# Decoder layer: gated recurrence, matrix-memory heads, cross-attention and feed-forward

A Trainium2 kernel in Tile, and a series of changes to it. Each change is traced through the code, then its result is given.

The kernel runs 256 prompt tokens and 8 sample tokens through one layer as a list of `steps`, each a group of TensorE matmuls over split float32r weights most with an evacuation deferred in `pend`. Between steps, generators registered with `side` write the recurrent, head, state and attention work; a `yield STEP` ends a generator's turn, and flags such as `ml["scr"]` and `ml["nn"]` make other code wait for a generator while the kernel is being written. Most large SBUF tiles share tag `B` with 26 slots of 1088 words, and PSUM banks come from two tags of four. Dependencies between instructions follow the order in which they are written, so a reader written after its writer waits for it.

## The inputs

The reference program's inputs, by name, type and shape:

~~~text
x_prompt: float32 [1, 256, 2048]
x_sample: float32 [8, 1, 2048]
mem_prompt: float32 [1, 256, 2048]
state_rg_h: float32 [1, 8, 1024]
state_rg_conv: float32 [1, 8, 3, 1024]
state_ml_C: float32 [1, 8, 4, 128, 256]
state_ml_n: float32 [1, 8, 4, 128]
state_ml_m: float32 [1, 8, 4]
cache_mem_k: float32 [1, 8, 256, 4, 512]
cache_mem_v: float32 [1, 8, 256, 4, 512]
g_mix: float32 [1, 2048]
w_in: float32 [1, 2048, 5128]
conv_w: float32 [1, 4, 1024]
conv_b: float32 [1, 1024]
w_rg_a: float32 [1, 8, 128, 128]
b_rg_a: float32 [1, 1024]
w_rg_x: float32 [1, 8, 128, 128]
b_rg_x: float32 [1, 1024]
rg_lambda: float32 [1, 1024]
b_ml_i: float32 [1, 4]
b_ml_f: float32 [1, 4]
g_rg_out: float32 [1, 1024]
g_ml_out: float32 [1, 1024]
w_out: float32 [1, 2048, 2048]
g_xa: float32 [1, 2048]
g_mem: float32 [1, 2048]
w_xa_q: float32 [1, 2048, 2048]
w_xa_k: float32 [1, 2048, 2048]
w_xa_v: float32 [1, 2048, 2048]
w_xa_o: float32 [1, 2048, 2048]
g_ffn: float32 [1, 2048]
w_ffn_gate: float32 [1, 2048, 5632]
w_ffn_up: float32 [1, 2048, 5632]
w_ffn_down: float32 [1, 5632, 2048]
g_final: float32 [2048]
~~~

## The kernel

This version passes the check below. Parts that the changes do not touch are left out, as marked.

~~~python
from contextlib import ExitStack
import numpy as np
import concourse.bass as bass
import concourse.tile as tile
from concourse import mybir
from concourse._compat import with_exitstack
from concourse.masks import make_identity
F32 = mybir.dt.float32
F32R = mybir.dt.float32r
I32 = mybir.dt.int32
AF = mybir.ActivationFunctionType
OP = mybir.AluOpType
AX = mybir.AxisListType
P = 128
D = 2048
KC = D // P
T = 256
NS = 8
N = T + NS
RGB = 8
H = 4
DFF = 5632
FPARTS = (16, 16, 12)
EPS = 1e-6
SLOT = 1088
ROW = 264
LEAD = 48
XSCALE = 512.0 ** -0.5
KSCALE = 128.0 ** -0.5
_V = {}
# ... lines 31 to 36 left out
NV = _o
STEP = object()
TCKW = {"schedule_with_timeline_sim": True}
class Engine:
    def __init__(self, engine, price):
        self._engine, self._price, self.clock = engine, price, 0.0
# ... lines 43 to 64 left out
def price_pe(name, n, a, k):
    if name == "transpose" or a[1].dtype == F32R:
        return max(0.112, 0.0025 + n * 0.000443)
    return 2 * max(0.112, n * 0.00085)
@with_exitstack
def layer_kernel(ctx: ExitStack, tc, xT, memT, vec, wrg, w_in, w_out, w_q, w_k, w_v, w_o,
# ... lines 71 to 75 left out
    const = ctx.enter_context(tc.tile_pool(name="const", bufs=1))
    sb = ctx.enter_context(tc.tile_pool(name="sb", bufs=1))
    psm = ctx.enter_context(tc.tile_pool(name="psm", bufs=1, space=bass.MemoryType.PSUM))
    drm = ctx.enter_context(tc.tile_pool(name="drm", bufs=1, space=bass.MemoryType.DRAM))
    ctx.enter_context(tc.manual_schedule(engines={mybir.EngineType.SP}))
    uid = [0]
    def nm(s):
        uid[0] += 1
        return f"{s}_{uid[0]}"
    def view(t, shape, skip=0):
        v = t[:, skip: skip + int(np.prod(shape[1:]))]
        if len(shape) == 2:
# ... lines 88 to 91 left out
    def B(shape, dt=F32, skip=0):
        return view(sb.tile([P, SLOT], dt, tag="B", bufs=NB, name=nm("B")), shape, skip)
    def tmp(w=N, tag="t"):
        t = sb.tile([P, N], F32, tag=tag, bufs=NT if tag == "t" else NL, name=nm(tag))
        return t[:, :w]
    def ltmp(w=N):
        return tmp(w, "lt")
    class Arr:
        def __init__(self, nb, w=N, dt=F32, lead=0):
            self.t, self.nb, self.w, self.dt, self.lead = {}, nb, w, dt, lead
        def tile(self, q):
            if q not in self.t:
                self.t[q] = B([P, min(4, self.nb), self.w], self.dt, skip=self.lead * (q % 2))
            return self.t[q]
        def __call__(self, c):
            return self.tile(c // 4)[:, c % 4, :]
    class HL:
        def __init__(self, nb, w=N):
            self.h, self.l = Arr(nb, w, F32R, 32), Arr(nb, w, F32R, 32)
        def __call__(self, c):
            return self.h(c), self.l(c)
    class Side:
        def __init__(self):
            self.t = {}
# ... lines 116 to 120 left out
        def __call__(self, c):
            b = self.both(c)
            return b[:, :T], b[:, T:]
    NB, NT, NL, NFL = 26, 6, 3, 2
    SLACK = 0.5
    POOLC = (6, 7, 14, 15)
    fin = {}
    steps = []
    LD, LS = 3, 1
    GATES = 8
    RGAT = (37, 37, 37, 38, 38, 38, 39, 39)
# ... lines 132 to 143 left out
    def raw_half(i, h):
        raws[i, h] = sb.tile([P, 1024], F32, tag="raw", bufs=5, name=nm("raw"))
        return raws[i, h]
    def split_half(i, h, parts=1, then=None):
        if i >= len(steps):
            return
        cols = steps[i][1]
        lo, hi = h * 1024, min(cols, (h + 1) * 1024)
        w = sb.tile([P, 2 * SLOT], F32R, tag="W", bufs=4, name=nm("W"))
        nr = (hi - lo) // P
        rows = w[:, LEAD: LEAD + nr * ROW].rearrange("p (r x) -> p r x", x=ROW)
        raw = raws[i, h][:, : hi - lo].rearrange("p (r x) -> p r x", x=P)
        pieces = [slice(r, r + nr // parts) for r in range(0, nr, nr // parts)]
        fused = i == GATES
        with tc.high_priority():
            for k, r in enumerate(pieces):
                src, wh, low = raw[:, r, :], rows[:, r, 0:P], rows[:, r, P: 2 * P]
                if fused:
                    wh, low, src = wh[:, :, 0:64], wh[:, :, 64:P], src[:, :, 0:64]
                st["split"] = act.activation(wh, src, AF.Copy)
                st["low"] = dve.tensor_sub(low, src, wh)
                if then:
                    then(k)
        splits[i, h] = w
    class W:
        def __init__(self, i):
            self.i = i
        def __call__(self, c):
            w, o = splits[self.i, c // 8], LEAD + c % 8 * ROW
            return w[:, o: o + P], w[:, o + P: o + 2 * P]
        def wide(self, c):
            o = LEAD + c % 2 * 4 * ROW
            w = splits[self.i, c // 2][:, o: o + 4 * ROW].rearrange("p (r x) -> p r x", x=ROW)
            return w[:, :, 0:P], w[:, :, P: 2 * P]
    def mm3(ps, a, b, start, stop):
        ah, al = a
        bh, bl = b
        pe.matmul(ps, ah, bh, start=start, stop=False)
        pe.matmul(ps, ah, bl, start=False, stop=False)
        return pe.matmul(ps, al, bh, start=False, stop=stop)
    st = {}
    gens = []
    class Gen:
        def __init__(self, g, prio=0):
            self.g, self.done, self.prio = g, False, prio
        def run(self, go):
            while not self.done and go():
# ... lines 191 to 195 left out
                if y is STEP:
                    break
    def side(g, prio=0):
        x = Gen(g, prio)
        gens.append(x)
        gens.sort(key=lambda q: q.prio)
        return x
# ... lines 203 to 212 left out
    def finish(cond):
        for _ in range(10000):
            if cond():
                return
            drip(True)
            pump(1e12)
        raise RuntimeError("side work does not end")
    drips = []
    def later(*fs, after=0):
        k = [after, list(fs)]
        drips.append(k)
        return k
# ... lines 225 to 235 left out
    def bank(tag="mm"):
        return psm.tile([P, 512], F32, tag=tag, bufs=4, name=nm(tag))
    vecs = const.tile([P, NV], F32, name="vecs")
    act.dma_start(vecs[:, 0:16], vec[:, 0:16])
    ident = const.tile([P, P], F32, name="ident")
    make_identity(nc, ident)
    ones = const.tile([P, P], F32, name="ones")
    dve.memset(ones, 1.0)
    ones_r = const.tile([P, P], F32R, name="ones_r")
    dve.tensor_copy(ones_r, ones)
    ident_r = const.tile([4, H], F32R, name="ident_r")
    dve.tensor_copy(ident_r, ident[0:4, 0:H])
    warm_act = const.tile([P, 1], F32, name="warm_act")
# ... lines 249 to 254 left out
    mask = const.tile([P, P], F32, name="mask")
    pool_e.affine_select(out=mask, in_=ones, pattern=[[1, P]], compare_op=OP.is_ge, fill=0.0,
                         base=0, channel_multiplier=-1)
    def V(name, j=0, w=1):
        o = _V[name][0] + j
        return vecs[:, o: o + w]
    def ctile(w):
        t = sb.tile([P, 16], F32, tag="c", bufs=8, name=nm("c"))
        return t[:, :w]
    def rsqrt(v, y):
        w = v.shape[-1]
        i = ctile(w).bitcast(I32)
        dve.tensor_single_scalar(i, v.bitcast(I32), 1, op=OP.logical_shift_right)
        dve.tensor_scalar(y.bitcast(I32), i, -1.0, 1597463007.0, op0=OP.mult, op1=OP.add)
        t = ctile(w)
        for _ in range(3):
            dve.tensor_mul(t, y, y)
            dve.scalar_tensor_tensor(t, t, -0.5, v, op0=OP.mult, op1=OP.mult)
            dve.scalar_tensor_tensor(y, t, 1.5, y, op0=OP.add, op1=OP.mult)
    WIN = (0, P, N - P)
    def token_sums(ps, acc, o=0, step=1):
# ... lines 276 to 278 left out
        return i
    def spread(ps, c, n=N):
        for j in range(2 if n == T else 3):
            lo, hi = (j * P, j * P + P) if j < 2 else (T, N)
            i = pe.matmul(ps[:, lo:hi], c[j].to_broadcast([P, P]), ident[:, P - (hi - lo):], start=True, stop=True)
        return i
# ... lines 285 to 325 left out
    def split(h, l, x, g):
        act.activation(h, x, AF.Copy, scale=g)
        dve.scalar_tensor_tensor(l, x, g, h.bitcast(F32), op0=OP.mult, op1=OP.subtract)
    def rstd_fin(ps, sums):
        v, r, t = ctile(3), ctile(3), ctile(3)
        dve.tensor_scalar(v, ps[:, :3], 1.0 / D, EPS, op0=OP.mult, op1=OP.add)
# ... lines 332 to 343 left out
        fin["ps"] = ps
        ps = bank("ax")
        st["spread"] = spread(ps, cols)
        act.activation(rstd, ps[:, :N], AF.Copy)
    xres = const.tile([P, KC, N], F32, name="xres")
    acc_x = const.tile([P, N], F32, name="acc_x")
    rstd = const.tile([P, N], F32, name="rstd")
    xn = HL(KC)
    st["xn"] = xn
    rg = {"zn": 0}
    def rg_coef():
        c = const.tile([P, 2 * RGB], F32, name="rgc")
        lam = V("lam", 0, 8)
        n_ = tmp(8)
        dve.scalar_tensor_tensor(n_, lam, -1.0, lam, op0=OP.mult, op1=OP.min)
        e = tmp(8)
        act.activation(e, n_, AF.Exp)
# ... lines 361 to 366 left out
        dve.tensor_scalar(c[:, 8:], m, -16.0, None, op0=OP.mult)
        rg["c"] = c
    def log1p(out, e):
        w = e.shape[-1]
# ... lines 371 to 383 left out
    cpo = const.tile([P, RGB, 3], F32, name="cpo")
    cso = const.tile([P, RGB, NS, 3], F32, name="cso")
    hlast = const.tile([P, RGB, 1 + NS], F32, name="hlast")
    def evac_rgx(n):
        def f(ps):
            if "xr" not in rg:
                rg["xr"] = Arr(RGB)
            if ("zt", n // 3) not in rg:
                rg["zt", n // 3] = B([P, 3, 292])
            z = zi = rg["zt", n // 3][:, n % 3, :]
            dve.memset(zi[:, 0:3], 0.0)
            smp = zi[:, 259:291].rearrange("p (b j) -> p b j", j=4)
            hist = V("cst", n * 24, 24).rearrange("p (b j) -> p b j", j=3)
            act.activation(smp[:, :, 0:3], hist, AF.Copy)
            dve.tensor_mul(zi[:, 3:259], ps[:, :T], rstd[:, :T])
            dve.tensor_mul(smp[:, :, 3:4], ps[:, T:N].rearrange("p (b j) -> p b j", j=1),
                           rstd[:, T:N].rearrange("p (b j) -> p b j", j=1))
            rg["z", n] = z
            if n >= 4:
                rg["zn"] = n + 1
        return f
    def rg_conv(n):
        zi = rg.pop(("z", n))
        if n % 3 == 0:
            rg["t"] = B([P, 3, 292])
        t = rg["t"][:, n % 3, :]
        smp = zi[:, 259:291].rearrange("p (b j) -> p b j", j=4)
        act.activation(cpo[:, n, :], zi[:, 256:259], AF.Copy)
        act.activation(cso[:, n, :, :], smp[:, :, 1:4], AF.Copy)
        w = [V("cw", j * 8 + n) for j in range(4)]
        dve.tensor_scalar(t[:, :288], zi[:, 0:288], w[0], V("cb", n), op0=OP.mult, op1=OP.add)
        dve.scalar_tensor_tensor(t[:, :288], zi[:, 1:289], w[1], t[:, :288], op0=OP.mult, op1=OP.add)
        dve.scalar_tensor_tensor(t[:, :288], zi[:, 2:290], w[2], t[:, :288], op0=OP.mult, op1=OP.add)
        xr = rg["xr"](n)
        dve.scalar_tensor_tensor(xr[:, :T], zi[:, 3:259], w[3], t[:, :T], op0=OP.mult, op1=OP.add)
        ts = t[:, 259:291].rearrange("p (b j) -> p b j", j=4)
        dve.scalar_tensor_tensor(xr[:, T:N].rearrange("p (b j) -> p b j", j=1), smp[:, :, 3:4], w[3],
                                 ts[:, :, 0:1], op0=OP.mult, op1=OP.add)
    def rg_gen():
        wr = [B([P, 8, P]), B([P, 8, P])]
        for j in range(2):
            sp.dma_start(wr[j], wrg[:, j * 8: j * 8 + 8, :])
        yield STEP
        gw = {}
        for q in range(2):
            for j in range(2):
                gw[j, q] = B([P, 4, 2 * P], F32R, skip=48)
                src = wr[j][:, 4 * q: 4 * q + 4, :]
                act.activation(gw[j, q][:, :, 0:P], src, AF.Copy)
                dve.tensor_sub(gw[j, q][:, :, P:], src, gw[j, q][:, :, 0:P].bitcast(F32))
                yield 0.7
        r, ig = Arr(RGB), Arr(RGB)
        for n in range(RGB):
            while rg["zn"] <= n:
                yield STEP
            rg_conv(n)
            if n % 2 == 0:
                x2 = B([P, 4, N], F32R)
            xh, xl = x2[:, n % 2 * 2, :], x2[:, n % 2 * 2 + 1, :]
            act.activation(xh, rg["xr"](n), AF.Copy)
            dve.tensor_sub(xl, rg["xr"](n), xh.bitcast(F32))
            yield STEP
            for t, j, b in ((r, 0, "ba"), (ig, 1, "bx")):
                ps = bank("ax")
                w = gw[j, n // 4][:, n % 4, :]
                mm3(ps[:, :N], (w[:, 0:P], w[:, P:]), (xh, xl), True, True)
                last = act.activation(t(n), ps[:, :N], AF.Sigmoid, bias=V(b, n))
            yield 0.1
        yield STEP
        xr, c = rg["xr"], rg["c"]
        e2 = Arr(RGB)
        for q in range(2):
            for n in range(4 * q, 4 * q + 4):
                with tc.issue_after(last.ins):
                    act.activation(e2(n), r(n), AF.Exp, scale=c[:, 8 + n: 9 + n])
                    le = act.activation(r(n), r(n), AF.Exp, scale=c[:, n: n + 1])
            dve.tensor_scalar(e2.tile(q), e2.tile(q), 1.0, -1.0, op0=OP.min, op1=OP.add)
            dve.tensor_mul(ig.tile(q), ig.tile(q), xr.tile(q))
            yield 2.0
        rg["le"] = le
        while "emc" not in ml:
            yield STEP
        for q in range(2):
            with tc.issue_after(ml["emc"].ins):
                act.activation(e2.tile(q), e2.tile(q), AF.Sqrt, scale=-1.0)
            dve.tensor_mul(ig.tile(q), ig.tile(q), e2.tile(q))
            yield 1.2
        h = Arr(RGB)
        rg["h"] = h
        for n in range(RGB):
            dve.tensor_tensor_scan(h(n)[:, :T], r(n)[:, :T], ig(n)[:, :T], 0.0, op0=OP.mult, op1=OP.add)
            yield 0.6
        h0 = V("h0", 0, 64).rearrange("p (n b) -> p n b", b=NS)
        for q in range(2):
            hq, rq_, iq = (t.tile(q)[:, :, T:N] for t in (h, r, ig))
            dve.tensor_mul(hq, rq_, h0[:, 4 * q: 4 * q + 4, :])
            dve.tensor_add(hq, hq, iq)
            act.activation(hlast[:, 4 * q: 4 * q + 4, :], h.tile(q)[:, :, T - 1: N], AF.Copy)
        pool_e.dma_start(o_h, hlast)
        pool_e.dma_start(o_cp, cpo)
        pool_e.dma_start(o_cs, cso)
        yield 0.3
    acc_rg = const.tile([P, N], F32, name="acc_rg")
    def evac_rgg(n):
        def f(ps):
            z = tmp()
            dve.tensor_mul(z, ps[:, :N], rstd)
            act.activation(z, z, AF.Gelu_apprx_tanh)
            h = rg["h"](n)
            dve.tensor_mul(h, h, z)
            sumsq(acc_rg, h, n == 0)
            if n == RGB - 1:
                st["rgout"] = side(rg_out(), 0)
        return f
    def rg_out():
# ... lines 499 to 514 left out
    bcs = const.tile([P, H, 16], F32, name="bcs")
    def evac_if(ps):
        R = Arr(7)
# ... lines 518 to 528 left out
    mrow = const.tile([4, 1 + NS], F32, name="mrow")
    gcol = const.tile([P, 2, H], F32, name="gcol")
    emc = const.tile([P, 3 * H], F32, name="emc")
    den = const.tile([P, 3 * H], F32, name="den")
    def ml_gates():
        R = ml["R"]
# ... lines 535 to 542 left out
        dve.tensor_sub(lf, u, lf)
        one = ones[0:4, 0:1].to_broadcast([4, T])
        dve.tensor_tensor_scan(b[:, :T], one, lf[:, :T], 0.0, op0=OP.mult, op1=OP.add)
        dve.tensor_sub(g[:, :T], li[:, :T], b[:, :T])
# ... lines 547 to 559 left out
        dve.tensor_sub(x16[:, 8:16], li[:, s], b[:, s])
        pool_e.dma_start(o_m, mrow)
        yield 3.0
        while "le" not in rg:
            yield STEP
        with tc.issue_after(rg["le"].ins):
            act.activation(x16, x16, AF.Exp)
        yield STEP
        ps = bank("ax")
        i4 = ident[0:4, 0:4]
        for j in range(2):
            pe.transpose(ps[:, 64 + 4 * j: 68 + 4 * j], g[:, j * P: j * P + P], i4)
        for j, w0 in enumerate(WIN):
            pe.transpose(ps[:, 72 + 4 * j: 76 + 4 * j], b[:, w0: w0 + P], i4)
        for h in range(H):
            pe.matmul(ps[:, h * 16: h * 16 + 16], ident[0:4, h: h + 1].to_broadcast([4, P]), x16,
                      start=True, stop=True)
        act.activation(bcs, ps[:, 0:64].rearrange("p (h j) -> p h j", j=16), AF.Copy)
        act.activation(gcol, ps[:, 64:72].rearrange("p (j h) -> p j h", h=H), AF.Copy)
        ml["emc"] = act.activation(emc, ps[:, 72:84], AF.Exp, scale=-1.0)
        yield 0.1
    def evac_qk(j):
        def f(ps):
            if j == 0:
                ml["qk"] = Arr(8)
            if j < 4:
                dve.tensor_mul(ml["qk"](j), ps[:, :N], rstd)
            else:
                dve.scalar_tensor_tensor(ml["qk"](j), ps[:, :N], KSCALE, rstd, op0=OP.mult, op1=OP.mult)
            if j == 7:
                ml["sg"] = side(ml_sample(), 3)
                side(ml_prompt(), 1)
                side(ml_values(), 2)
                ml["pg"] = side(ml_heads(), 2)
        return f
    def evac_v(j):
        def f(ps):
            if j == 0:
                ml["v"] = Arr(8)
            dve.tensor_mul(ml["v"](j), ps[:, :N], rstd)
            ml["vn"] = j + 1
        return f
    hT = {}
    scr = drm.tile([64, P], F32, name="scr")
    def ml_prompt():
        qk = ml["qk"]
        xr = ltmp(64)
        for j in range(2):
            dve.tensor_copy(xr[:, 32 * (1 - j): 32 * (1 - j) + 32].rearrange("p (h b) -> p h b", b=NS),
                            qk.tile(j)[:, :, T:N])
        yield STEP
        ps = bank("ax")
        pe.transpose(ps[0:64, 0:P], xr, ident)
        rows = ltmp(128)
        act.activation(rows[0:64, :], ps[0:64, 0:P], AF.Copy)
        pool_e.dma_start(scr, rows[0:64, :])
        ml["scr"] = True
        kt = B([P, 2, H, P])
        for tb in range(2):
            ps = bank("ax")
            for h in range(H):
                pe.transpose(ps[:, h * P: h * P + P], qk(4 + h)[:, tb * P: tb * P + P], ident)
            act.activation(kt[:, tb].rearrange("p h d -> p (h d)"), ps, AF.Copy)
            yield STEP
        while "gates" not in ml or not ml["gates"].done:
            yield STEP
        mhl = ml["mhl"]
        for h in range(H):
            sel = ident_r[:, h: h + 1].to_broadcast([4, P])
            bc = bank("ax")
            pe.matmul(bc[:, :T], sel, mhl[:, 0], start=True, stop=False)
            pe.matmul(bc[:, :T], sel, mhl[:, 1], start=False, stop=True)
            sps = bank("ax")
            q, k = qk(h), qk(4 + h)
            pe.matmul(sps[:, 0:256], k[:, 0:P], q[:, 0:T], start=True, stop=True)
            pe.matmul(sps[:, 256:384], k[:, P:T], q[:, P:T], start=True, stop=True)
            w = B([P, 1024])
            E, Pm, kw = w[:, 0:384], w[:, 384:768], w[:, 768:1024]
            ml["w", h] = (Pm, kw, E[:, 0:P])
            yield STEP
            dve.tensor_scalar(E[:, 0:256], bc[:, 0:T], gcol[:, 0, h: h + 1], 0.0, op0=OP.add, op1=OP.min)
            dve.tensor_scalar(E[:, 256:384], bc[:, P:T], gcol[:, 1, h: h + 1], 0.0, op0=OP.add, op1=OP.min)
            act.activation(E, E, AF.Exp)
            dve.tensor_mul(E[:, 0:128], E[:, 0:128], mask)
            dve.tensor_mul(E[:, 256:384], E[:, 256:384], mask)
            dve.tensor_mul(Pm, sps[:, 0:384], E)
            dve.tensor_add(E[:, 0:P], Pm[:, P:T], Pm[:, 256:384])
            act.activation(kw[:, 0:P], kt[:, 0, h, :], AF.Copy, scale=E[:, 255:256])
            act.activation(kw[:, P:T], kt[:, 1, h, :], AF.Copy, scale=E[:, 383:384])
            yield 1.0
            ml["pn"], ml["pi", h] = h + 1, st["i"]
    def ml_values():
        vts = ml["vts"] = [B([P, 2, 2, 258]), B([P, 2, 2, 258])]
        for t in vts:
            dve.memset(t[:, :, :, 256:258], 1.0)
        for h in range(H):
            while ml.get("vn", 0) < 2 * h + 2:
                yield STEP
            ps = bank("ax")
            for tb in range(2):
                for vb in range(2):
                    o = (tb * 2 + vb) * P
                    pe.transpose(ps[:, o: o + P], ml["v"](2 * h + vb)[:, tb * P: tb * P + P], ident)
            vt = vts[h // 2][:, :, h % 2, :]
            ml["vt", h] = vt
            act.activation(vt[:, :, 0:256], ps.rearrange("p (t v) -> p t v", t=2), AF.Copy)
            ml["vtn"] = h + 1
            yield STEP
    kspill = drm.tile([P, H, T], F32, name="kspill")
    vspill = drm.tile([2, P, 4 * 258], F32, name="vspill")
    def ml_heads():
        hT["t"] = Arr(8)
        hh = hT["t"]
        one = ones[:, 0:1]
        for h in range(H):
            while min(ml.get("pn", 0), ml.get("vtn", 0)) <= h:
                yield STEP
            while st["i"] < ml["pi", h] + 3:
                yield STEP
            vt = ml["vt", h]
            Pm, kw, p2 = ml["w", h]
            nps = bank("ax")
            for vb in range(2):
                o = vb * T
                pe.matmul(nps[:, o: o + T], vt[:, 0, vb * P: vb * P + P], Pm[:, 0:256], start=True, stop=False)
                pe.matmul(nps[:, o + P: o + T], vt[:, 1, vb * P: vb * P + P], Pm[:, 256:384],
                          start=False, stop=True)
            sp.dma_start(kspill[:, h, :], kw)
            if h % 2:
                sp.dma_start(vspill[h // 2], ml["vts"][h // 2].rearrange("p t h v -> p (t h v)"))
            dps = bank("ax")[:, 0:2]
            pe.matmul(dps[:, 0:1], Pm[:, 0:P], one, start=True, stop=True)
            pe.matmul(dps[:, 1:2], p2, one, start=True, stop=True)
            for vb in range(2):
                act.activation(hh(2 * h + vb)[:, 0:T], nps[:, vb * T: vb * T + T], AF.Copy)
            act.activation(den[:, 3 * h: 3 * h + 2], dps, AF.Abs)
        yield STEP
    cn = {}
# ... lines 698 to 708 left out
        if tb == 1:
            act.activation(cn["o"][:, h, :], cn["ps"][:, 0:258], AF.Copy)
    def state_store(lo, hi):
        sp.dma_start(o_pc[:, lo:hi, :], cn["o"][:, lo:hi, :])
    snew = const.tile([P, H, NS], F32, name="snew")
    nums = const.tile([P, 8, NS], F32, name="nums")
    vds = const.tile([P, 2, 2, NS], F32, name="vds")
    def ml_sample():
        while not ml["gates"].done:
            yield STEP
        qk = ml["qk"]
        ks, qs = qk.tile(1)[:, :, T:N], qk.tile(0)[:, :, T:N]
        sc, Dg = bcs[:, :, 0:8], bcs[:, :, 8:16]
        def fetch(h, b4):
            C, kq = B([P, 4, 2, P]), B([P, 2, 4, P])
            pool_e.dma_start(C, c0T[h, :, b4 * 4: b4 * 4 + 4])
            for j in range(2):
                r0 = j * 32 + h * 8 + b4 * 4
                src = scr[r0: r0 + 4, :].rearrange("b d -> (b d)")
                pool_e.dma_start(kq[:, j].rearrange("p b d -> p (b d)"), src.partition_broadcast(P))
            return C, kq
        while "scr" not in ml:
            yield STEP
        ahead = fetch(0, 0)
        kd = ltmp(32).rearrange("p (h b) -> p h b", b=NS)
        dve.tensor_mul(kd, ks, Dg)
        n0 = V("n0", 0, 32).rearrange("p (h b) -> p h b", b=NS)
        dve.tensor_mul(snew, n0, sc)
        dve.tensor_add(snew, snew, kd)
        pool_e.dma_start(o_sn, snew)
        qn_ = ltmp(152)
        dve.memset(qn_[:, 0:120], 0.0)
        dve.tensor_mul(qn_[:, 120:152].rearrange("p (h b) -> p h b", b=NS), snew, qs)
        yield 0.6
        yield STEP
        ps = bank("ax")
        for h in range(H):
            pe.matmul(ps[:, h: h + 1], qn_[:, 8 * h: 8 * h + P], ones[:, 0:1], start=True, stop=True)
        yield STEP
        act.activation(den.rearrange("p (h j) -> p h j", j=3)[:, :, 2:3],
                       ps[:, 0:4].rearrange("p (h j) -> p h j", j=1), AF.Abs)
        yield STEP
        for h in range(H):
            while ml.get("vn", 0) < 2 * h + 2:
                yield STEP
            vd = vds[:, h % 2]
            dve.tensor_mul(vd, ml["v"].tile(h // 2)[:, h % 2 * 2: h % 2 * 2 + 2, T:N],
                           Dg[:, h: h + 1, :].to_broadcast([P, 2, NS]))
            for b4 in range(2):
                C, kq = ahead
                n = 2 * h + b4 + 1
                if n < 2 * H:
                    ahead = fetch(n // 2, n % 2)
                for bb in range(4):
                    b = b4 * 4 + bb
                    t2 = tmp(256).rearrange("p (v d) -> p v d", d=P)
                    for vb in range(2):
                        act.activation(t2[:, vb, :], kq[:, 0, bb, :], AF.Copy,
                                       scale=vd[:, vb, b: b + 1])
                    dve.scalar_tensor_tensor(C[:, bb], C[:, bb], sc[:, h, b: b + 1], t2, op0=OP.mult, op1=OP.add)
                    for vb in range(2):
                        dve.scalar_tensor_tensor(t2[:, 0, :], C[:, bb, vb, :], 1.0, kq[:, 1, bb, :], op0=OP.mult,
                                                 op1=OP.mult, accum_out=nums[:, 2 * h + vb, b: b + 1])
                    yield 0.8
                pool_e.dma_start(o_sc[h, :, b4 * 4: b4 * 4 + 4], C)
        yield 0.1
    def ml_norm():
        while not (ml["pg"].done and ml["sg"].done) or st["i"] < 33:
            yield STEP
        hh = hT["t"]
        a = B([P, H, N])
        for h in range(H):
            for vb in range(2):
                act.activation(hh(2 * h + vb)[:, T:N], nums[:, 2 * h + vb, :], AF.Copy)
            sumsq(a[:, h, :], hh(2 * h), True)
            sumsq(a[:, h, :], hh(2 * h + 1), False)
            yield 0.35
        yield STEP
        ps = bank("ax")
        r, v, f = ctile(12), ctile(12), ctile(12)
        def sums(h):
            i = token_sums(ps, a[:, h, :], 3 * h)
            if h == 0:
                dve.tensor_max(r.rearrange("p (h j) -> p j h", j=3), den.rearrange("p (h j) -> p j h", j=3),
                               emc.rearrange("p (j h) -> p j h", h=H))
                dve.reciprocal(r, r)
                dve.tensor_mul(v, r, r)
            if h == H - 1:
                dve.scalar_tensor_tensor(v, ps[:, 0:12], 1.0 / 256, v, op0=OP.mult, op1=OP.mult)
                dve.tensor_scalar(v, v, EPS, None, op0=OP.add)
                rsqrt(v, f)
                dve.tensor_mul(f, f, r)
            return i
        fp = bank("ax")
        hl = B([P, 2, N], F32R)[0:4]
        def turn():
            fj = f.rearrange("p (h j) -> p j h", j=3)
            for j, w0 in enumerate((0, P, T)):
                w = min(P, N - w0)
                i = pe.matmul(fp[0:4, w0: w0 + w], fj[:, j, :], ident[:, P - w:], start=True, stop=True)
            act.activation(hl[:, 0], fp[0:4, :N], AF.Copy)
            dve.tensor_sub(hl[:, 1], fp[0:4, :N], hl[:, 0].bitcast(F32))
            return i
        def scale(h):
            ps = bank("ax")
            sel = ident_r[:, h: h + 1].to_broadcast([4, P])
            for k in range(2):
                i = pe.matmul(ps[:, :N], sel, hl[:, k], start=k == 0, stop=k == 1)
            with tc.issue_after(st["low"].ins):
                for vb in range(2):
                    dve.tensor_mul(hh(2 * h + vb), hh(2 * h + vb), ps[:, :N])
            ml["nn"] = h + 1
            return i
        for h in range(H):
            later(lambda h=h: sums(h), after=1)
        for h in range(H):
            if h == 0:
                later(turn, after=19)
            k = later(lambda h=h: scale(h), after=1 if h else 6)
        while k[1]:
            yield STEP
    def evac_o(j):
        def f(ps):
            z = tmp()
            dve.tensor_mul(z, ps[:, :N], rstd)
            act.activation(z, z, AF.Sigmoid)
            if j == 0:
                st["yml"] = HL(8)
            finish(lambda: ml.get("nn", 0) > j // 2)
            dve.tensor_mul(z, z, hT["t"](j))
            split(*st["yml"](j), z, V("g_ml", j))
        return f
    def proj(src, rhs, evac, cols=2048, n=N, need=()):
        def f(i):
            ps = bank()
            w = W(i)
            nch = cols // P
            for c in range(nch):
                d = st.pop("drip", None)
                if c == 0:
                    d = st.get("edge")
                if d is None:
                    m = mm3(ps[:, :n], w(c), rhs(c), c == 0, c == nch - 1)
                else:
                    with tc.issue_after(d.ins):
                        m = mm3(ps[:, :n], w(c), rhs(c), c == 0, c == nch - 1)
                if drips:
                    with tc.issue_after(m.ins):
                        drip()
            return ps
        steps.append((src, cols, f, evac, need))
    rx = lambda c: st["xn"](c)
    first = [bank("ax"), bank("ax"), bank(), bank()]
    def pe_first(q):
        def f(i):
            w = W(i)
            for n in range(4):
                for c in range(4):
                    mm3(first[n][:, :N], w(4 * n + c), rx(4 * q + c), q + c == 0, q + c == 6)
        return f
    def evac_first(_):
        for n in (2, 3, 0, 1):
            evac_rgx(n)(first[n])
        rg["zn"] = 4
    for q in range(4):
        steps.append((w_in[q], 2048, pe_first(q), evac_first if q == 3 else None, ()))
    for n in range(4, RGB):
        proj(w_in[n], rx, evac_rgx(n))
# ... lines 877 to 894 left out
        def f(ps):
            x = xres[:, m, :]
            dve.tensor_add(x, x, ps[:, :N])
            if key is None:
                return
            if m == 0:
                st[key] = HL(KC)
            split(*st[key](m), x, V(gname, m))
            sumsq(acc_x, x, m == 0)
            if m == KC - 1:
                st["rstd_" + key] = side(last(), -1)
        return f
    def norm_x():
        yield from rstd_from(acc_x, rstd, D)
    def norm_f():
        yield from rstd_wide(acc_x, rstd, D)
    def final(m):
        def f(ps):
            x = xres[:, m, :]
            if m == 0:
                st["y"] = Arr(KC)
            if m < KC - 1:
                dve.tensor_add(x, x, ps[:, :N])
                sumsq(acc_x, x, m == 0)
            else:
                state_mm(0, 0)
                state_mm(0, 1)
                state_mm(1, 0)
                sq = tmp()
                with tc.high_priority():
                    for lo, hi in ((0, P), (P, N)):
                        dve.tensor_add(x[:, lo:hi], x[:, lo:hi], ps[:, lo:hi])
                        act.activation(sq[:, lo:hi], x[:, lo:hi], AF.Square)
                    for lo, hi in ((0, P), (P, N)):
                        dve.tensor_add(acc_x[:, lo:hi], acc_x[:, lo:hi], sq[:, lo:hi])
                sums = bank("ax")
                last = token_sums(sums, acc_x)
            act.activation(st["y"](m), x, AF.Copy, scale=V("g_final", m))
            if m == 0:
                act.activation(warm_act, acc_x[:, 0:1], AF.Sqrt)
            elif m == KC - 1:
                rstd_fin(sums, last)
                with tc.issue_after(st["spread"].ins):
                    state_mm(3, 0)
                    state_mm(3, 1)
        return f
    def mem_gen():
        raw = Arr(KC, T)
        for i in range(4):
            pool_e.dma_start(raw.tile(i), memT[:, i * 4: i * 4 + 4, :])
# ... lines 945 to 960 left out
    def ry(c):
        return st["yrg"](c) if c < 8 else st["yml"](c - 8)
# ... lines 963 to 966 left out
    qsm = const.tile([P, KC, NS], F32, name="qsm")
    osm = const.tile([P, KC, NS], F32, name="osm")
    ssm = const.tile([P, H, NS], F32, name="ssm")
    def evac_q(j):
        def f(ps):
            if j == 0:
                qn["t"] = Arr(KC, T)
            dve.tensor_mul(qn["t"](j), ps[:, :T], rstd[:, :T])
            dve.tensor_mul(qsm[:, j, :], ps[:, T:N], rstd[:, T:N])
            qn["n"] = j + 1
            if j == 3:
                st["dk"] = side(dec_k(), 5)
                st["dv"] = side(dec_v(), 4)
# ... lines 980 to 982 left out
    def dec_k():
        for h in range(H):
            while qn["n"] < 4 * h + 4:
                yield STEP
            for b in range(NS):
# ... lines 988 to 992 left out
                w = sb.tile([P, 264], F32, tag="dw", bufs=2, name=nm("dw"))
                wr = sb.tile([P, 2, T], F32R, tag="dr", bufs=2, name=nm("dr"))
# ... lines 995 to 1042 left out
        def f(ps):
            if j == 0:
                kv["k", h] = HL(4, T)
            t = tmp(T)
            act.activation(t, ps[:, T:], AF.Copy)
            dve.tensor_add(t, t, ps[:, :T])
            pool_e.dma_start(o_k[:, 4 * h + j, :], t)
            kh, kl = kv["k", h](j)
            act.activation(kh, t, AF.Copy)
            pool_e.tensor_sub(kl, t, kh.bitcast(F32))
            if j == 3:
                st["att", h] = side(attend(h), 1)
        return f
    def pe_v(h, k4):
        def f(i):
            if k4 == 0:
                kv["vps"] = [bank(), bank()]
            w = W(i)
            for c in range(4):
                kc = k4 * 4 + c
                mh, ml_ = rm(kc)
                wh, wl = w.wide(c)
                for tb in range(2):
                    ps = kv["vps"][tb].rearrange("p (r x) -> p r x", x=P)
                    s = slice(tb * P, tb * P + P)
                    pe.matmul(ps, mh[:, s], wh, start=(kc == 0), stop=False)
                    pe.matmul(ps, mh[:, s], wl, start=False, stop=False)
                    pe.matmul(ps, ml_[:, s], wh, start=False, stop=(kc == KC - 1))
            return kv["vps"]
        return f
    def evac_vm(h):
        def f(vps):
            vv = B([P, 2, 512], F32R), B([P, 2, 512], F32R)
            kv["v", h] = vv
            vf = B([P, 2, 512])
            for tb in range(2):
                vh = vv[0][:, tb, :]
                act.activation(vh, vps[tb], AF.Copy)
                dve.tensor_sub(vv[1][:, tb, :], vps[tb], vh.bitcast(F32))
                act.activation(vf[:, tb, :], vps[tb], AF.Copy)
                pool_e.dma_start(o_v[tb * P: tb * P + P, h * 512: h * 512 + 512], vf[:, tb, :])
            kv["vn"] = h + 1
        return f
    def attend(h):
        qh, ql = B([P, 4, T], F32R), B([P, 4, T], F32R)
        q = qn["t"].tile(h)
# ... lines 1089 to 1092 left out
        K = kv["k", h]
# ... lines 1094 to 1157 left out
    def ro(c):
        return st["o"](c)
    held = {}
    def pe_o(m):
        def f(i):
            ps = bank()
            w = W(i)
            if m >= 2:
                for c in range(KC):
                    mm3(ps[:, :N], w(c), ro(c), c == 0, c == KC - 1)
                return ps
            held[m] = (ps, w)
            for c in range(12):
                mm3(ps[:, :N], w(c), ro(c), c == 0, False)
            if m == 0:
                finish(lambda: st["att", 3].done)
            else:
                for q in (0, 1):
                    for c in range(12, KC):
                        mm3(held[q][0][:, :N], held[q][1](c), ro(c), False, c == KC - 1)
            return ps
# ... lines 1179 to 1193 left out
        def g(ps):
            fz["g"] = ps
# ... lines 1196 to 1221 left out
    def load_x(lo, hi):
        sp.dma_start(xres[:, lo:hi, :], xT[:, lo:hi, :])
# ... lines 1224 to 1237 left out
        def split_x(*cs):
            for c in cs:
                split(*xn(c), xres[:, c, :], V("g_mix", c))
# ... lines 1241 to 1244 left out
    def square(q):
        s = B([P, 4, N])
        act.activation(s, xres[:, 4 * q: 4 * q + 4, :], AF.Square)
        if q == 0:
            sq["t"] = s
            return
        with tc.high_priority():
            if q < 3:
                dve.tensor_add(sq["t"], sq["t"], s)
            if q > 1:
                t = sq["t"] if q == 2 else s
                dve.tensor_add(t[:, 0:2, :], t[:, 0:2, :], t[:, 2:4, :])
                dve.tensor_add(t[:, 0, :], t[:, 0, :], t[:, 1, :])
            if q == 3:
                dve.tensor_add(acc_x, sq["t"][:, 0, :], s[:, 0, :])
    def first_norm():
        ps = bank("ax")
        v, r = ctile(3), ctile(3)
        def sums():
            i = token_sums(ps, acc_x, N)
            dve.tensor_scalar(v, ps[:, N: N + 3], 1.0 / D, EPS, op0=OP.mult, op1=OP.add)
            rsqrt(v, r)
            return i
        def scale():
            i = spread(ps, [r[:, j: j + 1] for j in range(3)])
            act.activation(rstd, ps[:, :N], AF.Copy)
            return i
        later(sums, after=10)
        k = later(scale, after=9)
        while k[1]:
            yield STEP
        yield 0.1
    pend = []
    for i, (src, cols, pef, evf, need) in enumerate(steps):
        load_piece(i + LD - 1)
        if i == 5:
            st["rg"] = side(rg_gen(), 0)
        if i == 6:
            finish(lambda: fn.done)
        for q in need:
            if q in st:
                finish(lambda: st[q].done)
        st["i"] = i
        if i not in (4, 5, 34, 35, 36):
            with tc.high_priority(300):
                for e, x in pend:
                    e(x)
            pend = []
        now = pe.clock
        dve.clock, act.clock = max(dve.clock, now), max(act.clock, now)
        parts = 2 if i == 0 else 1
        split_half(i + LS, 0, parts)
        if i + LS < len(steps) and steps[i + LS][1] > 1024:
            split_half(i + LS, 1, parts)
        ps = pef(i)
        if i == 36:
            with tc.high_priority(300):
                for e, x in pend:
                    e(x)
            pend = []
        if 1 <= i < 4:
            with tc.issue_after(st["split"].ins):
                for q in ((0, 1), (2,), (3,))[i - 1]:
                    square(q)
        if i == 3:
            fn = side(first_norm(), -1)
        if i == 6:
            with tc.issue_after(st["split"].ins), tc.issue_after(st["low"].ins):
                rg_coef()
        if evf is not None:
            pend.append((evf, ps))
        load_piece(i + LD)
        pump(pe.clock + SLACK)
        if i == 24:
            ml["ng"] = side(ml_norm(), -1)
        if i == len(steps) - 12:
            state_load()
        if i == 40:
            st["memg"] = side(mem_gen(), 7)
    for e, x in pend:
        e(x)
    for h in range(3):
        state_store(h, h + 1)
    for lo, hi in ((0, 1), (1, 2), (2, 4), (4, 6), (6, 8), (8, 10), (10, 12), (12, 16)):
        if lo == 12:
            state_store(3, 4)
        for c in range(lo, hi):
            e, r = (pool_e, rstd) if c in POOLC else (dve, fin["ps"][:, :N])
            e.tensor_mul(st["y"](c), st["y"](c), r)
        sp.dma_start(o_y[:, lo:hi, :], st["y"].tile(lo // 4)[:, lo % 4: lo % 4 + hi - lo, :])
_OUTS = [("o_y", (P, KC, N)), ("o_h", (P, RGB, 1 + NS)), ("o_cp", (P, RGB, 3)), ("o_cs", (P, RGB, NS, 3)),
         ("o_pc", (P, H, 258)), ("o_sc", (H, P, NS, 2, P)), ("o_sn", (P, H, NS)), ("o_m", (4, 1 + NS)),
         ("o_k", (P, KC, T)), ("o_v", (T, D))]
def _blocks(w, m=P):
    k, mm = w.shape
    return np.ascontiguousarray(w.reshape(k // P, P, mm // m, m).transpose(2, 1, 0, 3)).reshape(mm // m, P, -1)
def _layout(i):
    f = lambda n: np.asarray(i[n])
    x = np.concatenate([f("x_prompt")[0], f("x_sample")[:, 0]], axis=0)
    col = lambda v: v.reshape(-1, P).T
    vec = np.zeros((P, NV), np.float32)
    def put(n, a):
        o, w = _V[n]
        vec[:a.shape[0], o: o + w] = a
# ... lines 1349 to 1395 left out
def kernel(**inputs):
# ... lines 1397 to 1400 left out
    args = [nc.dram_tensor(k, v.shape, mybir.dt.from_np(v.dtype), kind="ExternalInput").ap()
            for k, v in arrays.items()]
    args += [nc.dram_tensor(k, s, F32, kind="ExternalOutput").ap() for k, s in _OUTS]
# ... lines 1404 to 1427 left out
~~~

## The check

Each version is built for the chip and then run in the instruction-level simulator with its race detector on. The run must end, and the outputs must be finite and agree with the reference within bounds. A version can fail by a data race (a PSUM bank conflict among them), a semaphore race, a deadlock, NaN or inf, wrong values, a read of memory that it has not written, or a refusal by the build. The simulator fills memory that was never written with NaN and refuses most reads of bytes that still belong to an earlier tile. Tile gives a tile its slot at its first write; tiles of one tag take their slots in the order in which the code first writes them, while other ready work may be reordered; a deadlock over slots is found when the kernel is built.

## Change 1, to the kernel above

~~~diff
--- before.py
+++ after.py
@@ -388,9 +388,8 @@
         def f(ps):
             if "xr" not in rg:
                 rg["xr"] = Arr(RGB)
-            if ("zt", n // 3) not in rg:
-                rg["zt", n // 3] = B([P, 3, 292])
-            z = zi = rg["zt", n // 3][:, n % 3, :]
+            z = B([P, 2, 292])
+            zi = z[:, 0, :]
             dve.memset(zi[:, 0:3], 0.0)
             smp = zi[:, 259:291].rearrange("p (b j) -> p b j", j=4)
             hist = V("cst", n * 24, 24).rearrange("p (b j) -> p b j", j=3)
@@ -403,10 +402,8 @@
                 rg["zn"] = n + 1
         return f
     def rg_conv(n):
-        zi = rg.pop(("z", n))
-        if n % 3 == 0:
-            rg["t"] = B([P, 3, 292])
-        t = rg["t"][:, n % 3, :]
+        z = rg.pop(("z", n))
+        zi, t = z[:, 0, :], z[:, 1, :]
         smp = zi[:, 259:291].rearrange("p (b j) -> p b j", j=4)
         act.activation(cpo[:, n, :], zi[:, 256:259], AF.Copy)
         act.activation(cso[:, n, :, :], smp[:, :, 1:4], AF.Copy)
@@ -423,30 +420,15 @@
         wr = [B([P, 8, P]), B([P, 8, P])]
         for j in range(2):
             sp.dma_start(wr[j], wrg[:, j * 8: j * 8 + 8, :])
-        yield STEP
-        gw = {}
-        for q in range(2):
-            for j in range(2):
-                gw[j, q] = B([P, 4, 2 * P], F32R, skip=48)
-                src = wr[j][:, 4 * q: 4 * q + 4, :]
-                act.activation(gw[j, q][:, :, 0:P], src, AF.Copy)
-                dve.tensor_sub(gw[j, q][:, :, P:], src, gw[j, q][:, :, 0:P].bitcast(F32))
-                yield 0.7
         r, ig = Arr(RGB), Arr(RGB)
         for n in range(RGB):
             while rg["zn"] <= n:
                 yield STEP
             rg_conv(n)
-            if n % 2 == 0:
-                x2 = B([P, 4, N], F32R)
-            xh, xl = x2[:, n % 2 * 2, :], x2[:, n % 2 * 2 + 1, :]
-            act.activation(xh, rg["xr"](n), AF.Copy)
-            dve.tensor_sub(xl, rg["xr"](n), xh.bitcast(F32))
             yield STEP
             for t, j, b in ((r, 0, "ba"), (ig, 1, "bx")):
                 ps = bank("ax")
-                w = gw[j, n // 4][:, n % 4, :]
-                mm3(ps[:, :N], (w[:, 0:P], w[:, P:]), (xh, xl), True, True)
+                pe.matmul(ps[:, :N], wr[j][:, n, :], rg["xr"](n), start=True, stop=True)
                 last = act.activation(t(n), ps[:, :N], AF.Sigmoid, bias=V(b, n))
             yield 0.1
         yield STEP
@@ -588,7 +570,7 @@
                 dve.scalar_tensor_tensor(ml["qk"](j), ps[:, :N], KSCALE, rstd, op0=OP.mult, op1=OP.mult)
             if j == 7:
                 ml["sg"] = side(ml_sample(), 3)
-                side(ml_prompt(), 1)
+                side(ml_prompt(), 2)
                 side(ml_values(), 2)
                 ml["pg"] = side(ml_heads(), 2)
         return f
@@ -603,6 +585,7 @@
     scr = drm.tile([64, P], F32, name="scr")
     def ml_prompt():
         qk = ml["qk"]
+        yield STEP
         xr = ltmp(64)
         for j in range(2):
             dve.tensor_copy(xr[:, 32 * (1 - j): 32 * (1 - j) + 32].rearrange("p (h b) -> p h b", b=NS),
~~~

The change gives each recurrent block its own `B` tile holding `zi` and `t`, feeds the gates with unsplit fp32 matmuls on `wr` and `rg["xr"]`, and starts `ml_prompt` later at priority 2. Two things are to be checked: whether the 26 `B` slots can be granted in first-write order with `wr` read until the last gate matmul, and whether `ml_prompt` sets `scr` and `pn` for its waiters.

Each `z` is `B([P, 2, 292])`, 584 of a slot's 1088 words. `xn` holds eight `B` slots, and the reads of the four `square` tiles are all written by trip 3. Then come two `wr`, eight `z`, and two tiles each of `xr`, `r` and `ig`: 8 + 2 + 8 + 6 = 24 of 26, and 26 with the two tiles of `R` that `evac_if` and `ml_gates` open. The last read of block n's `z` is in `rg_conv(n)`, which needs only `xr`. So five `z` go back by block 4, where `r.tile(1)` and `ig.tile(1)` are first written. Block 7's matmul on `wr[j][:, n, :]` needs no later tile, so `wr` is released.

`gens.sort(key=lambda q: q.prio)` is stable, and `ml_prompt` is added before `ml_values` and `ml_heads`, so at priority 2 it still leads them. The added `yield STEP` costs one turn. Its store and `ml["scr"] = True` come before its only wait, on `ml["gates"]`; `ml_gates` waits on `rg["le"]`, which `rg_gen` sets without `ml_prompt`. `ml_sample` loops on `"scr" not in ml` and `ml_heads` on `pn`, so both read after the write.

Verdict: it passes the check.

Result: the version passed the check.

## Change 2, on top of change 1

~~~diff
--- before.py
+++ after.py
@@ -747,7 +747,7 @@
                     t2 = tmp(256).rearrange("p (v d) -> p v d", d=P)
                     for vb in range(2):
                         act.activation(t2[:, vb, :], kq[:, 0, bb, :], AF.Copy,
-                                       scale=vd[:, vb, b: b + 1])
+                                       scale=ml["v"](2 * h + vb)[:, T + b: T + b + 1])
                     dve.scalar_tensor_tensor(C[:, bb], C[:, bb], sc[:, h, b: b + 1], t2, op0=OP.mult, op1=OP.add)
                     for vb in range(2):
                         dve.scalar_tensor_tensor(t2[:, 0, :], C[:, bb, vb, :], 1.0, kq[:, 1, bb, :], op0=OP.mult,
@@ -782,34 +782,17 @@
                 rsqrt(v, f)
                 dve.tensor_mul(f, f, r)
             return i
-        fp = bank("ax")
-        hl = B([P, 2, N], F32R)[0:4]
-        def turn():
-            fj = f.rearrange("p (h j) -> p j h", j=3)
-            for j, w0 in enumerate((0, P, T)):
-                w = min(P, N - w0)
-                i = pe.matmul(fp[0:4, w0: w0 + w], fj[:, j, :], ident[:, P - w:], start=True, stop=True)
-            act.activation(hl[:, 0], fp[0:4, :N], AF.Copy)
-            dve.tensor_sub(hl[:, 1], fp[0:4, :N], hl[:, 0].bitcast(F32))
-            return i
-        def scale(h):
+        for h in range(H):
+            k = later(lambda h=h: sums(h), after=3 if h else 1)
+        while k[1]:
+            yield STEP
+        for h in range(H):
             ps = bank("ax")
-            sel = ident_r[:, h: h + 1].to_broadcast([4, P])
-            for k in range(2):
-                i = pe.matmul(ps[:, :N], sel, hl[:, k], start=k == 0, stop=k == 1)
-            with tc.issue_after(st["low"].ins):
-                for vb in range(2):
-                    dve.tensor_mul(hh(2 * h + vb), hh(2 * h + vb), ps[:, :N])
+            spread(ps, [f[:, 3 * h + j: 3 * h + j + 1] for j in range(3)])
+            for vb in range(2):
+                dve.tensor_mul(hh(2 * h + vb), hh(2 * h + vb), ps[:, :N])
+            yield 0.7
             ml["nn"] = h + 1
-            return i
-        for h in range(H):
-            later(lambda h=h: sums(h), after=1)
-        for h in range(H):
-            if h == 0:
-                later(turn, after=19)
-            k = later(lambda h=h: scale(h), after=1 if h else 6)
-        while k[1]:
-            yield STEP
     def evac_o(j):
         def f(ps):
             z = tmp()
~~~

The change takes the scale of the `t2` products straight from `ml["v"]` instead of `vd`, and applies the head norm in `ml_norm` through `spread` instead of `turn` and `scale`. Two things are to be checked: whether the factor `Dg` enters the update of `C` exactly once, and whether each `hh` pair is multiplied by its `f` columns before `evac_o` reads it.

In the version it starts from, the key rows of `scr` are plain: `xr` is copied from `qk.tile(j)[:, :, T:N]`, so `kq[:, 0]` is the key without a gate. `Dg` is `bcs[:, :, 8:16]`, and it reached `C` only through `vd`, the value times `Dg`. The multiply into `vd` is still written, but nothing reads it. Now `t2` is key times bare value, and `C[:, bb]` becomes `C` times `sc` plus that: `Dg` enters zero times. `snew` still adds `kd`, which has `Dg`.

For the norm, `while k[1]` puts the four `spread` calls after `sums(3)`, which completes `f`. Both `hh` multiplies of head h stand before `ml["nn"] = h + 1`, and `evac_o(j)` waits for `nn` above `j // 2`. This place holds.

The first does not. The `C` stored to `o_sc` is wrong wherever `Dg` is not 1. `nums` sums the same `C` and is copied into `hh(2 * h + vb)[:, T:N]`, so the sample tokens of the layer's output are wrong too. The prompt columns never read `C`.

Verdict: it gives wrong values.

Result: the version gave wrong values.

~~~text
output 0 (1, 256, 2048): relative error 5.826e-06 (under 2e-2 is asked for); farthest at (0, 213, 122): 0.7370468378067017 for 0.736996591091156
output 1 (8, 1, 2048): relative error 2.786e-01 (under 2e-2 is asked for); farthest at (2, 0, 718): -0.6488474607467651 for -2.4026644229888916
output 2 (1, 1, 1024): relative error 3.362e-06 (under 2e-2 is asked for); farthest at (0, 0, 976): 0.9746488332748413 for 0.9746577739715576
output 3 (1, 1, 3, 1024): relative error 6.231e-07 (under 2e-2 is asked for); farthest at (0, 0, 0, 491): -0.3894641399383545 for -0.3894609212875366
output 4 (1, 1, 4, 128, 256): relative error 3.163e-06 (under 2e-2 is asked for); farthest at (0, 0, 0, 6, 110): -0.5152391791343689 for -0.5152463316917419
[cut]
~~~

## Change 3, to the kernel above

~~~diff
--- before.py
+++ after.py
@@ -799,34 +799,17 @@
                 rsqrt(v, f)
                 dve.tensor_mul(f, f, r)
             return i
-        fp = bank("ax")
-        hl = B([P, 2, N], F32R)[0:4]
-        def turn():
-            fj = f.rearrange("p (h j) -> p j h", j=3)
-            for j, w0 in enumerate((0, P, T)):
-                w = min(P, N - w0)
-                i = pe.matmul(fp[0:4, w0: w0 + w], fj[:, j, :], ident[:, P - w:], start=True, stop=True)
-            act.activation(hl[:, 0], fp[0:4, :N], AF.Copy)
-            dve.tensor_sub(hl[:, 1], fp[0:4, :N], hl[:, 0].bitcast(F32))
-            return i
-        def scale(h):
+        for h in range(H):
+            k = later(lambda h=h: sums(h), after=3 if h else 1)
+        while k[1]:
+            yield STEP
+        for h in range(H):
             ps = bank("ax")
-            sel = ident_r[:, h: h + 1].to_broadcast([4, P])
-            for k in range(2):
-                i = pe.matmul(ps[:, :N], sel, hl[:, k], start=k == 0, stop=k == 1)
-            with tc.issue_after(st["low"].ins):
-                for vb in range(2):
-                    dve.tensor_mul(hh(2 * h + vb), hh(2 * h + vb), ps[:, :N])
+            spread(ps, [f[:, 3 * h + j: 3 * h + j + 1] for j in range(3)])
+            for vb in range(2):
+                dve.tensor_mul(hh(2 * h + vb), hh(2 * h + vb), ps[:, :N])
+            yield 0.7
             ml["nn"] = h + 1
-            return i
-        for h in range(H):
-            later(lambda h=h: sums(h), after=1)
-        for h in range(H):
-            if h == 0:
-                later(turn, after=19)
-            k = later(lambda h=h: scale(h), after=1 if h else 6)
-        while k[1]:
-            yield STEP
     def evac_o(j):
         def f(ps):
             z = tmp()
@@ -1285,7 +1268,7 @@
             if q in st:
                 finish(lambda: st[q].done)
         st["i"] = i
-        if i not in (4, 5, 34, 35, 36):
+        if i not in (4, 5, 34, 35):
             with tc.high_priority(300):
                 for e, x in pend:
                     e(x)
@@ -1297,11 +1280,6 @@
         if i + LS < len(steps) and steps[i + LS][1] > 1024:
             split_half(i + LS, 1, parts)
         ps = pef(i)
-        if i == 36:
-            with tc.high_priority(300):
-                for e, x in pend:
-                    e(x)
-            pend = []
         if 1 <= i < 4:
             with tc.issue_after(st["split"].ins):
                 for q in ((0, 1), (2,), (3,))[i - 1]:
~~~

The change applies the head norm in `ml_norm` through four `spread` calls instead of `turn` and `scale`, and writes the evacuations pending in trip 36 before its `pef` rather than after. Two things are to be checked: whether `spread` puts the right `f` column on each token of `hh`, and whether `finish` in `evac_o` can reach the needed `ml["nn"]` at the new place.

`spread` multiplies `c[j].to_broadcast([P, P])` by `ident[:, P - (hi - lo):]`, so column lo + n of `ps` receives partition P - (hi - lo) + n of `c[j]`. For j = 0 and 1 that is partition n, tokens n and 128 + n. For j = 2 it is partitions 120 to 127 of a window that `WIN` starts at 136, tokens 256 to 263. The three starts share a bank, but the Trainium skill ("PSUM — Partial Sum Buffer") says a start clears written bits, not data, and nothing accumulates after. `while k[1]` puts this behind `sums(3)`, which completes `f`.

Both places of the `pend` loop stand after `st["i"] = i` in trip 36, so `st["i"] < 33` and `st["i"] < ml["pi", h] + 3` read 36 at either. `split_half` and `pef` lay between, and `finish` calls `drip(True)` and `pump(1e12)` itself. `evac_o` opens four `yml` tiles beside `xn` 8, `hT` 2, `rg["h"]` 2 and `a` 1: 17 of 26 `B` slots, 21 with four for `yrg`, so it does not need step 36's matmuls to release `xn`.

Verdict: it passes the check.

Result: the version passed the check.

## Change 4, to the kernel above

~~~diff
--- before.py
+++ after.py
@@ -588,7 +588,7 @@
                 dve.scalar_tensor_tensor(ml["qk"](j), ps[:, :N], KSCALE, rstd, op0=OP.mult, op1=OP.mult)
             if j == 7:
                 ml["sg"] = side(ml_sample(), 3)
-                side(ml_prompt(), 1)
+                side(ml_prompt(), 2)
                 side(ml_values(), 2)
                 ml["pg"] = side(ml_heads(), 2)
         return f
@@ -603,6 +603,7 @@
     scr = drm.tile([64, P], F32, name="scr")
     def ml_prompt():
         qk = ml["qk"]
+        yield STEP
         xr = ltmp(64)
         for j in range(2):
             dve.tensor_copy(xr[:, 32 * (1 - j): 32 * (1 - j) + 32].rearrange("p (h b) -> p h b", b=NS),
~~~

The change lowers `ml_prompt` from priority 1 to priority 2 and adds a `yield STEP` before its first instruction. Two things are to be checked: whether the changed first-write order of `B` tiles among `ml_prompt`, `ml_values` and the other side work still lets every tile get a slot, and whether `scr` and `pn` are still produced for `ml_sample` and `ml_heads`, which wait on them.

A priority orders turns and `yield STEP` ends one, so what moves in the sequence of first writes is `kt`, four `w`, two `vts`, two `hT` tiles and the `C`/`kq` pairs. Held beside them can be `xn` 8, `qk` 2, `v` 2 and `rg["h"]` 2: 23 in all, 25 with one pair, whatever the order. The pair that `ahead` opens takes slot 26 and then that of the previous `kq`, whose last read is its own batch's `accum_out`. `r`, `ig` and `e2` are six tiles; while they wait for `emc`, no `w` or pair exists, since both wait for `gates`.

`ml_prompt` is added before `ml_values` and `ml_heads`, and `gens.sort` is stable, so it leads them at priority 2. It writes the store to `scr` and sets `ml["scr"] = True` before its one wait, on `ml["gates"]`. `ml_gates` waits for `rg["le"]`, which `rg_gen` sets without `ml_prompt`, so the head loop runs and `pn` climbs to 4. `ml_sample` loops until `"scr"` is present and `ml_heads` until `pn` exceeds h, so a later producer only delays them.

Verdict: it passes the check.

Result: the version passed the check.

## Change 5, on top of change 1

~~~diff
--- before.py
+++ after.py
@@ -710,8 +710,6 @@
                 src = scr[r0: r0 + 4, :].rearrange("b d -> (b d)")
                 pool_e.dma_start(kq[:, j].rearrange("p b d -> p (b d)"), src.partition_broadcast(P))
             return C, kq
-        while "scr" not in ml:
-            yield STEP
         ahead = fetch(0, 0)
         kd = ltmp(32).rearrange("p (h b) -> p h b", b=NS)
         dve.tensor_mul(kd, ks, Dg)
~~~

The change removes the loop in which `ml_sample` waits for `"scr"` to appear in `ml` before its first `fetch`. Two things are to be checked: whether `ml_prompt` has always issued its store to `scr` in code order before `fetch(0, 0)` reads it, and whether the `C` and `kq` tiles of that fetch can get `B` slots at the place where they are first written.

`ml_prompt` reaches its store in three turns: the leading `yield STEP`; the copies into `xr` and a second `yield STEP`; then `pe.transpose`, `rows` and `pool_e.dma_start(scr, rows[0:64, :])`. In front of `ahead = fetch(0, 0)`, `ml_sample` keeps one wait, `while not ml["gates"].done`. `ml_gates` needs `rg["le"]` and nothing of `ml_prompt`, and its step, `GATES = 8`, lies before the eight `evac_qk` steps whose last one creates both generators. So `gates` can be done by the first round, in which `ml_prompt`, at priority 2, yields at once, and `ml_sample`, at priority 3, then passes its wait and writes the fetch.

That fetch reads `scr[r0: r0 + 4, :]` into `kq` while no store to `scr` has been written. No dependency holds the read back; the store, written afterwards, is merely ordered behind it. The read finds DRAM that was never written, which is NaN.

The slots are no obstacle. `C` and `kq` are 1024 words each, and beside `xn` 8, `qk` 2, `vts` 2, `mhl` 1 and eight tiles of `r`, `ig`, `e2` and `h` they make 23 of 26.

Verdict: it produces NaN or inf.

Result: the version produced NaN or inf.

~~~text
NonfiniteError: scr_106 has 65536 nan elements, 100%
~~~

## Change 6, to the kernel above

~~~diff
--- before.py
+++ after.py
@@ -751,9 +751,6 @@
         for h in range(H):
             while ml.get("vn", 0) < 2 * h + 2:
                 yield STEP
-            vd = vds[:, h % 2]
-            dve.tensor_mul(vd, ml["v"].tile(h // 2)[:, h % 2 * 2: h % 2 * 2 + 2, T:N],
-                           Dg[:, h: h + 1, :].to_broadcast([P, 2, NS]))
             for b4 in range(2):
                 C, kq = ahead
                 n = 2 * h + b4 + 1
@@ -764,7 +761,7 @@
                     t2 = tmp(256).rearrange("p (v d) -> p v d", d=P)
                     for vb in range(2):
                         act.activation(t2[:, vb, :], kq[:, 0, bb, :], AF.Copy,
-                                       scale=vd[:, vb, b: b + 1])
+                                       scale=ml["v"](2 * h + vb)[:, T + b: T + b + 1])
                     dve.scalar_tensor_tensor(C[:, bb], C[:, bb], sc[:, h, b: b + 1], t2, op0=OP.mult, op1=OP.add)
                     for vb in range(2):
                         dve.scalar_tensor_tensor(t2[:, 0, :], C[:, bb, vb, :], 1.0, kq[:, 1, bb, :], op0=OP.mult,
~~~

The change drops the `vd` product in `ml_sample` and takes the scale of the `t2` activations straight from the sample columns of `ml["v"]`. Two things are to be checked: whether the tiles of `ml["v"]`, now read until the last `t2` of each head, leave `B` slots grantable in first-write order, and whether the update of `C` carries the factor `Dg` exactly once.

`ml["v"]` is `Arr(8)`, two `B` tiles. Their last reader becomes the `t2` activation, which needs only the `kq` of its own batch, fetched one batch before. Beside them can stand `xn` 8, `qk` 2, `kt` 1, `w` 4, `vts` 2, `hT` 2 and `rg["h"]` 2, 23 together, and 25 with one `C`/`kq` pair. The next pair uses slot 26 and the slot of the preceding `kq`. Every tile is granted.

For the factor, follow the key. `ml_prompt` copies `qk.tile(j)[:, :, T:N]` into `xr`, transposes it and stores it in `scr`, so `kq[:, 0, bb, :]` is the key without `Dg`. The scale is now the bare value column `T + b`. `t2` is key times value, and the update leaves `C` times `sc` plus `t2`, with `Dg` nowhere. `kd` still carries `Dg` into `snew` and so into `den`.

`C` goes to `o_sc` with each update off by the factor `Dg`. `nums` is summed from that `C` and becomes the sample columns of `hh`, while the old term keeps its weight, so the head norm cannot cancel the error.

Verdict: it gives wrong values.

Result: the version gave wrong values.

~~~text
output 0 (1, 256, 2048): relative error 5.847e-06 (under 2e-2 is asked for); farthest at (0, 213, 122): 0.7370479106903076 for 0.736996591091156
output 1 (8, 1, 2048): relative error 2.786e-01 (under 2e-2 is asked for); farthest at (2, 0, 718): -0.6488475799560547 for -2.4026644229888916
output 2 (1, 1, 1024): relative error 3.360e-06 (under 2e-2 is asked for); farthest at (0, 0, 143): -0.712042510509491 for -0.7120513916015625
output 3 (1, 1, 3, 1024): relative error 6.231e-07 (under 2e-2 is asked for); farthest at (0, 0, 0, 491): -0.3894641399383545 for -0.3894609212875366
output 4 (1, 1, 4, 128, 256): relative error 3.163e-06 (under 2e-2 is asked for); farthest at (0, 0, 0, 6, 110): -0.5152391791343689 for -0.5152463316917419
[cut]
~~~
